# A change to a kernel

A Trainium2 kernel in raw Bass. Each change is traced through the code before it is run; then its result is given, and at the end why.

## The inputs

From the reference program:

~~~python
D_MODEL = 1024
BATCH = 1
SEQ = 256
DEPTH = 1
MEM_LEN = 256
MEM_HEADS = 4
MEM_HEAD_DIM = D_MODEL // MEM_HEADS
A_HEADS = 8
A_HEAD_DIM = 64
A_WIDTH = A_HEADS * A_HEAD_DIM
MOBA_BLOCK = 256
MOBA_TOPK = 3
B_HEADS = 4
B_QK_DIM = 64
B_V_DIM = 2 * B_QK_DIM
B_QK_WIDTH = B_HEADS * 2 * B_QK_DIM
B_WIDTH = B_HEADS * B_V_DIM
MIX_WIDTH = A_WIDTH + B_WIDTH
IN_WIDTH = 3 * A_WIDTH + 2 * B_QK_WIDTH + B_WIDTH
IN_SPLITS = [A_WIDTH, 2 * A_WIDTH, 3 * A_WIDTH, 3 * A_WIDTH + B_QK_WIDTH, 3 * A_WIDTH + 2 * B_QK_WIDTH]
N_ATT_HEADS = A_HEADS + B_HEADS
REL_BUCKETS = 32
REL_MAX_DIST = 128
D_FF = -(-8 * D_MODEL // (3 * 256)) * 256
Q_BLOCK = 128
EPS = 1e-6
NEG_INF = -1e30
DEPTH_2 = 2
HEAD_DIM = 64
ATTN_Q_HEADS = 8
ATTN_KV_HEADS = 2
ATTN_GROUP = ATTN_Q_HEADS // ATTN_KV_HEADS
WINDOW = 128
ATTN_BLOCK = 128
ROPE_THETA = 10000.0
ATTN_WIDTH = ATTN_Q_HEADS * HEAD_DIM
KV_WIDTH = ATTN_KV_HEADS * HEAD_DIM
CONV_WIDTH = D_MODEL // 2
SHORT_CONV_K = 3
GLA_HEADS = 4
def setup_inputs(seed=0):
    out = dict(first_inputs(seed))
    for name, value in second_inputs(seed + 1).items():
        if name != "x":
            out[name + "_2"] = value
    return out
def setup_inputs(seed=0):
    import zlib
    import numpy as np
    out = dict(_drawn_inputs(seed))
    spreads = {}
    factors = {'moba_out_g': 3.037,
     'diff_subln_g': 3.437,
     'cross_norm_g': 8.0,
     'mem_norm_g': 8.0,
     'ffn_norm_g': 3.022,
     'ffn_conv_b_2': 3.083,
     'ple_norm_2': 5.677,
     'hy_q_norm_2': 8.0,
     'hy_k_norm_2': 8.0,
     'gla_gate_bias_2': 2.961,
     'gla_o_norm_2': 3.019,
     'hy_sinks_2': 6.493}
    for name, (base, spread) in spreads.items():
        noise = np.random.default_rng([zlib.crc32(name.encode()), seed]).standard_normal(out[name].shape)
        drawn = base * np.exp(spread * noise) if base else spread * noise
        out[name] = __import__('jax').numpy.asarray(drawn.astype(out[name].dtype))
    for name, factor in factors.items():
        out[name] = (out[name] * factor).astype(out[name].dtype)
    return out
~~~

## The kernel

This version passes the check below. Parts that the changes do not touch are left out, as marked.

~~~python
from contextlib import ExitStack
import math
import numpy as np
import concourse.bass as bass
from concourse import mybir
F32 = mybir.dt.float32
F32R = mybir.dt.float32r
I32 = mybir.dt.int32
U8 = mybir.dt.uint8
ALU = mybir.AluOpType
ACT = mybir.ActivationFunctionType
AX_X = mybir.AxisListType.X
P = 128
T = 256
TT = T // P
DM = 1024
# ... lines 17 to 19 left out
U = 3
# ... lines 21 to 23 left out
EPS = 1e-6
MASKED = -1e30
QK_SCALE = 0.125
LAMBDA_INIT = 0.8 - 0.6 * math.exp(-0.3 * 0)
N_DIST = 384
# ... lines 29 to 34 stand in the diff
          ("ffn_norm_g", 8), ("final_norm_g", 8), ("mix_norm_2", 16), ("ffn_norm_2", 16), ("ple_norm_2", 16),
          ("gla_o_norm_2", 2), ("gla_gate_bias_2", 4), ("hy_conv_w_2", 12), ("hy_q_norm_2", 1), ("hy_k_norm_2", 1)]
PCOL = {}
_n = 0
for _name, _rows in PARAMS:
# ... lines 40 to 42 left out
CONV_COL = N_PARAM
N_CONV = 2 * 3 * 2 * FT
CONVB_COL = CONV_COL + N_CONV
# ... lines 46 to 51 left out
FIRST, COUNT, FIRST_OUT = {}, {}, {}
# ... lines 53 to 61 left out
        self.engine, self.taken, self.sent = engine, {}, {}
        self.per_turn = {}
    def next(self, sem, events=1):
        self.taken[sem] = self.taken.get(sem, 0) + events
        return self.taken[sem]
    def one(self, sem):
        self.sent[sem] = self.sent.get(sem, 0) + 1
        return 1
# ... lines 70 to 98 left out
def program(nc, io, out):
    with ExitStack() as stack:
# ... lines 101 to 114 left out
        A, B = (a_hi, a_lo), (b_hi, b_lo)
        sq = sb("sq", [2, 2 * T])
        sq_sum = sb("sq_sum", [2 * T])
        mean_sq = sb("mean_sq", [2 * T])
        rough = sb("rough", [2 * T])
        newton = sb("newton", [2 * T])
# ... lines 121 to 137 left out
        ones = const[:, C_ONES:C_ONES + P]
# ... lines 139 to 143 left out
        H = place["at"]
        H_SIZE = 52 * 1024
        TR = H + H_SIZE
        assert TR + 20 * 1024 <= nc.sbuf_usable_end, (TR + 20 * 1024, nc.sbuf_usable_end)
        KB = 1024
# ... lines 149 to 193 left out
        hy_att = at("hy_att", TR + 4128 + 4 * KB, [4, T])
# ... lines 195 to 199 left out
        gla = at("gla", H, [24, T])
        gla_v = at("gla_v", H + 24 * KB, [TT, DM])
# ... lines 202 to 205 left out
        gla_w = [at("gla_w0", H + 46 * KB, [4, T]), at("gla_w1", TR + 8 * KB, [4, T])]
        gla_lr = at("gla_lr", H + 50 * KB, [T])
        gla_o = at("gla_o", TR, [8, T])
# ... lines 209 to 211 left out
        G = [stack.enter_context(nc.psum_tensor(f"g{i}", [P, 512], F32)) for i in range(U)]
        D = [stack.enter_context(nc.psum_tensor(f"d{i}", [P, 512], F32)) for i in range(5)]
        STAT = 4
# ... lines 215 to 219 left out
        chunk_done, evicted = sem("chunk_done"), sem("evicted")
        full_dve, full_act = sem("full_dve"), sem("full_act")
        drained_dve, drained_act = sem("drained_dve"), sem("drained_act")
        x_ready, x_gated, x_normed = sem("x_ready"), sem("x_gated"), sem("x_normed")
        x_hi_done, x_split = sem("x_hi_done"), sem("x_split")
        sq_done, sq_added, sq_total, sq_for_pe = sem("sq_done"), sem("sq_added"), sem("sq_total"), sem("sq_for_pe")
        mean_done, rough_done = sem("mean_done"), sem("rough_done")
        max_done, exp_done, probs_done = sem("max_done"), sem("exp_done"), sem("probs_done")
        mixed_ready = sem("mixed_ready")
# ... lines 229 to 234 left out
        lr_scaled, lr_ready, logit_done, soft_done, decay_done, expo_done, level_ready, gla_scores_done, silu_done = (
# ... lines 236 to 241 left out
        act_own, dve_own = sem("act_own"), sem("dve_own")
# ... lines 243 to 251 left out
        def flat(ap):
            return ap.rearrange("p a t -> p (a t)")
        def tile_at(ap, j):
            return flat(ap)[:, bass.ds(j * T, T)]
        def as_tiles(ap, width=T):
            return ap.rearrange("p (f t) -> p f t", t=width)
        def pair_at(ap, j):
# ... lines 259 to 264 stand in the diff
            count = Counts(sp)
            def load(c, slot):
                if reused(c):
                    sp.wait_ge(lo_dve, c - (U - 1))
# ... lines 269 to 288 left out
            sp.wait_ge(drained_act, ATT_HEADS)
            sp.dma_start(bias_dram, bias_rows[:].rearrange("p h c -> p (h c)")).then_inc(bias_stored, 16)
            sp.wait_ge(bias_stored, count.next(bias_stored, 16))
            width = ATT_HEADS * N_DIST
# ... lines 293 to 311 left out
        def _(pe):
# ... lines 313 to 315 left out
            def acquire(b):
                if b in free_at:
                    pe.wait_ge(*free_at[b])
            def fill(b, last, full, drained):
                if last is not None:
                    last.then_inc(full, 1)
                due[drained] = due.get(drained, 0) + 1
                free_at[b] = (drained, due[drained])
                return free_at[b]
            def mm(out, lhsT, rhs, start=True, stop=True):
                return pe.matmul(out, lhsT, rhs, start=start, stop=stop, skip_group_check=True)
            def turn(out, src, n=P):
                return pe.transpose(out, src, ident[0:n, 0:n])
            def chunk(name, j, jm, moving, fresh=False):
                c, n = j + FIRST[name], j + FIRST_OUT[name]
                slot, bank = (FIRST[name] + jm) % U, G[(FIRST_OUT[name] + jm) % U]
                pe.wait_ge(lo_dve, c + 1)
                pe.wait_ge(lo_pool, c + 1)
                if reused(n):
                    pe.wait_ge(evicted, n - (U - 1))
                for k in range(KT):
                    if fresh:
                        pe.wait_ge(x_split, count.next(x_split))
                    for f in range(2):
                        cols = slice(k * 2 * P + f * P, k * 2 * P + (f + 1) * P)
                        to = bank[:, f * T:(f + 1) * T]
                        mm(to, w_hi[:, slot, cols], moving[0][:, k, :], k == 0 and f == 0, False)
                        mm(to, w_hi[:, slot, cols], moving[1][:, k, :], False, False)
                        last = mm(to, w_lo[:, slot, cols], moving[0][:, k, :], False, k == KT - 1)
                last.then_inc(chunk_done, 1)
# ... lines 346 to 378 left out
            for j in range(W_IN_Q):
                chunk("w_in", j, j % U, A, fresh=j == 0)
# ... lines 381 to 383 left out
                if j == 1:
                    pe.wait_ge(got_small, count.next(got_small, 16 * 4))
                    pe.wait_ge(masked_row, count.next(masked_row))
                    for h in range(ATT_HEADS):
                        acquire(h % 4)
                        column = table[0:N_BUCKETS + 1, h:h + 1].broadcast_to([N_BUCKETS + 1, P])
# ... lines 390 to 402 stand in the diff
                    acquire(b)
                    for i, m in enumerate(maps_of(b, t)):
                        half = slice((m % 2) * 64, (m % 2) * 64 + 64)
                        last = mm(D[b][:, i * keys:(i + 1) * keys], q[half, q0 + m // 2, t * P:(t + 1) * P], key(m)[half, 0:keys])
                    fill(b, last, full_dve, drained_dve)
            def weigh_values(heads, values, place_of, per_bank, probs, probs_t):
                turned = {}
                for step in range(heads + 1):
                    if step < heads:
                        b = step % 2
                        acquire(b)
                        for i in range(3):
                            last = turn(D[b][:, i * P:(i + 1) * P], probs[:, step, i * P:(i + 1) * P])
                        turned[step] = fill(b, last, full_act, drained_act)
                    if step >= 1:
# ... lines 418 to 420 left out
                        pe.wait_ge(*turned[h])
# ... lines 422 to 425 left out
                        if h % per_bank == per_bank - 1:
                            fill(b, last, full_act, drained_act)
# ... lines 428 to 431 left out
            def turn_mem_values(j):
                pe.wait_ge(evicted, FIRST_OUT["w_cv"] + j + 1)
# ... lines 434 to 437 left out
                return fill(STAT, last, full_act, drained_act)
            pe.wait_ge(evicted, W_IN_Q)
# ... lines 440 to 448 left out
            pe.wait_ge(evicted, 10)
# ... lines 450 to 452 left out
            pe.wait_ge(sq_for_pe, count.next(sq_for_pe, 2))
# ... lines 454 to 459 left out
            pe.wait_ge(evicted, COUNT["w_in"])
# ... lines 461 to 465 left out
            for b in range(2):
                pe.wait_ge(sq_for_pe, count.next(sq_for_pe))
# ... lines 468 to 477 left out
            for b in range(4):
# ... lines 479 to 484 left out
                fill(b, last, full_dve, drained_dve)
# ... lines 486 to 491 left out
            turned = {}
            for step in range(5):
                if step == 2:
                    mem_v_turned[3] = turn_mem_values(3)
                if step < 4:
# ... lines 497 to 500 left out
                    turned[step] = fill(step % 2, last, full_act, drained_act)
                if step >= 1:
                    h = step - 1
                    b = 2 + h % 2
                    pe.wait_ge(*turned[h])
# ... lines 506 to 511 left out
                    last.then_inc(full_act, 1)
# ... lines 513 to 528 left out
            for i in range(3):
                pe.wait_ge(sq_for_pe, count.next(sq_for_pe))
# ... lines 531 to 535 left out
            for i in range(3):
                pe.wait_ge(qk_normed, count.next(qk_normed))
                acquire(i)
                for f in range(tiles_of[i]):
                    last = mm(D[i][:, f * T:(f + 1) * T], rot_half, hy_qk[:, 2 * i + f, :])
                fill(i, last, full_dve, drained_dve)
            acquire(3)
            for t in range(TT):
                last = turn(D[3][:, t * P:(t + 1) * P], hy[:, 5, t * P:(t + 1) * P])
            hy_v_turned = fill(3, last, full_act, drained_act)
            chunk("hy_in", 5, 5 % U, A)
            pe.wait_ge(qk_rotated, count.next(qk_rotated))
            acquire(STAT)
            pe.wait_ge(*fill(STAT, mm(D[STAT][:, 0:T], swap_half, hy_qk[:, 4, :]), full_act, drained_act))
            def hy_key(m):
# ... lines 551 to 562 stand in the diff
                pe.wait_ge(p_split, count.next(p_split))
                chunk_k(f"proj{layer}", 0, 0, (p_hi, p_lo), 0)
                for b in range(4):
                    fill(b, None, None, drained_dve)
                for j in range(COUNT[f"gate{layer}"]):
                    chunk(f"gate{layer}", j, j % U, moving, fresh=j == 0)
                    if j == 0:
                        norm_sum()
            ffn(1, A)
            embedding(1, B)
            def gla_chunk(j):
                chunk("gla_in", j, j % U, A, fresh=j == 0)
            gla_chunk(0)
# ... lines 576 to 583 left out
            for b in (1, 2):
# ... lines 585 to 588 left out
                fill(b, last, full_dve, drained_dve)
            gla_chunk(2)
            gla_chunk(3)
            def gla_level(i):
                if i == 0:
                    pe.wait_ge(evicted, FIRST_OUT["gla_in"] + 4)
                else:
                    pe.wait_ge(level_ready, count.next(level_ready))
                for t in range(TT):
                    b = (2 * i + t) % 4
                    cols = slice(t * P, (t + 1) * P)
                    acquire(b)
                    for h in range(4):
                        k, q = (gla[:, 4 + h, cols], gla[:, h, cols]) if i == 0 else (gla_w[i % 2][:, h, cols],) * 2
                        last = mm(D[b][:, h * P:(h + 1) * P], k, q)
# ... lines 604 to 620 stand in the diff
                for f in range(2):
                    v = slice((2 * b + f) * P, (2 * b + f + 1) * P)
                    to = D[b][:, f * T:(f + 1) * T]
                    mm(to[:, 0:P], gla_v[:, 0, v], gla_s[:, 0, b, :], f == 0, True)
# ... lines 625 to 637 stand in the diff
            embedding(2, B)
        @block.scalar
        def _(act):
            count = Counts(act)
            count.per_turn = {s: 16 for s in loaded}
            def fn(out, in_, func=ACT.Copy, **kw):
                return act.activation(out, in_, func, **kw)
            def split_hi(c, slot):
# ... lines 646 to 650 left out
                fn(w_hi[:, slot, :], raw[:, slot, :]).then_inc(hi_done, 1)
            def ahead(name, j, jm):
                split_hi(j + (FIRST[name] + AHEAD), (FIRST[name] + jm + AHEAD) % U)
            def out_count(name, j):
                return j + (FIRST_OUT[name] + 1)
            def loop(n, body, peel=3, function=ACT.Copy):
                count.each(n, body, peel, lambda: act.preload_act_table(function))
            def hi_parts(moving, first, src, gains=None):
                for f in range(len(src)):
                    scale = {} if gains is None else {"scale": gains[f]}
                    fn(moving[0][:, first + f, :], src[f], **scale).then_inc(x_hi_done, 1)
            def prep_pair(moving, gain, g0, src, i):
                if moving is not None:
                    hi_parts(moving, 2 * i, [src[:, 2 * i + f, :] for f in range(2)], [pcol(gain, g0 + 2 * i + f) for f in range(2)])
                pair = flat(src[:, 2 * i:2 * i + 2, :])
                if i == 0:
                    fn(sq_sum[:], pair, ACT.Square).then_inc(sq_done, 1)
                else:
                    if i == 3:
                        act.wait_ge(sq_added, count.next(sq_added, 2) - 1)
                    fn(sq[:, i % 2, :], pair, ACT.Square).then_inc(sq_done, 1)
            def prep(ready, moving, gain, g0=0):
                for i in range(KT // 2):
# ... lines 674 to 683 stand in the diff
                    last = fn(s[:, m, cols], s[:, m, cols], ACT.Exp, bias=neg_max[:, t, m:m + 1], accum_out=row_sum[:, t, m:m + 1])
                last.then_inc(exp_done, 1)
            def from_bank(out, in_):
                act.wait_ge(full_act, count.next(full_act))
                fn(out, in_).then_inc(drained_act, count.one(drained_act))
            def weigh_values(heads, per_bank, probs_t, att, after):
                for step in range(heads + 1):
                    if step < heads:
                        from_bank(probs_t[:, step % 4, 0:3 * P], D[step % 2][:, 0:3 * P])
                    if step >= 1 and (step - 1) % per_bank == per_bank - 1:
                        i = (step - 1) // per_bank
                        from_bank(flat(att[:, 2 * i:2 * i + 2, :]), D[2 + i][:])
                        act.wait_ge(drained_act, count.sent[drained_act])
                        after(i)
            def square_of(att):
                def after(i):
                    fn(sq[:, i, :], flat(att[:, 2 * i:2 * i + 2, :]), ACT.Square).then_inc(sq_for_pe, 1)
                return after
            def residual(name, moving, gain, g0=0):
                for j in range(COUNT[name]):
                    ahead(name, j, j % U)
                    act.wait_ge(evicted, out_count(name, j))
# ... lines 706 to 713 left out
            for j in range(W_IN_Q):
# ... lines 715 to 717 left out
                if j == 1:
# ... lines 719 to 721 left out
                    fn(lam_exp[:], lam_dot[:], ACT.Exp).then_inc(lam_exp_done, 1)
# ... lines 723 to 728 left out
            def values_to_tokens(v, f0, banks):
                for t, b in enumerate(banks):
                    from_bank(v[:, t, f0 * P:(f0 + 4) * P], D[b][:])
            def mem_values(j):
                act.wait_ge(full_act, count.next(full_act))
                for t in range(TT):
                    last = fn(mem_v[t][:, j * 2 * P:(j + 1) * 2 * P], D[STAT][:, t * 2 * P:(t + 1) * 2 * P])
                last.then_inc(drained_act, count.one(drained_act))
# ... lines 737 to 756 left out
            for b in range(2):
                rough_rstd(2 * T)
                act.wait_ge(mixed_ready, count.next(mixed_ready))
# ... lines 760 to 772 left out
            for step in range(5):
# ... lines 774 to 777 left out
                if step >= 1:
                    h = step - 1
                    act.wait_ge(full_act, count.next(full_act))
                    hi_parts(A, 2 * h, [D[2 + h % 2][:, d * T:(d + 1) * T] for d in range(2)])
            residual("w_co", B, "ffn_norm_g")
            def hidden_hi(j, jm, ring):
                act.wait_ge(hid_done, count.next(hid_done))
                fn(tile_at(hid_hi, j), ring[:, jm % U, :]).then_inc(hid_hi_done, 1)
# ... lines 786 to 788 left out
            def gated_body(j, jm):
# ... lines 790 to 793 left out
                fn(gate_act[:, jm, :], gate_z[:, jm, :], ACT.Silu).then_inc(act_done, 1)
# ... lines 795 to 801 left out
            fn(cos_t[:], rope_r[:, 1, :], ACT.Sin).then_inc(rope_done, 1)
# ... lines 803 to 805 left out
            def hy_ahead(j):
                ahead("hy_in", j, j % U)
# ... lines 808 to 811 left out
            for i in range(3):
                act.wait_ge(evicted, out_count("hy_in", i))
                tiles = slice(2 * i, min(2 * i + 2, 5))
                fn(flat(hy_rot[:, tiles, :]), flat(hy[:, tiles, :]), ACT.Square).then_inc(sq_for_pe, 1)
            hy_ahead(3)
            for i in range(3):
                rough_rstd((2, 2, 1)[i] * T)
            hy_ahead(4)
            from_bank(flat(hy_v), D[3][:, 0:T])
            hy_ahead(5)
            from_bank(hy_kswap[:], D[STAT][:, 0:T])
            for t, cols in ((1, slice(P, 3 * P)), (0, slice(0, P))):
                act.wait_ge(max_done, count.next(max_done))
                fn(hy_sink[:, t, :], hy_sink[:, t, :], ACT.Exp).then_inc(sink_done, 1)
                for m in range(8):
# ... lines 827 to 836 stand in the diff
            residual("hy_out", A, "ffn_norm_2")
            def conv_ffn(layer, moving, ple_moving):
                name = f"up{layer}"
                def column(base, tap, f, j):
                    return par[:, bass.ds(j + (base + ((layer - 1) * tap[1] + tap[0]) * 2 * FT + f * FT), 1)]
                def gelu(j, jm):
                    act.wait_ge(conv_done, count.next(conv_done))
                    fn(conv_gelu[:, jm % U, :], conv_out[:, jm % U, 0, :], ACT.Gelu).then_inc(act_done, 1)
                def body(j, jm):
# ... lines 846 to 849 left out
                    act.wait_ge(evicted, out_count(name, j))
                    for f in range(2):
                        last = fn(conv_out[:, jm, f, :], conv_in[:, jm, f, 2:2 + T], ACT.Identity,
                                  scale=column(CONV_COL, (2, 3), f, j), bias=column(CONVB_COL, (0, 1), f, j))
# ... lines 854 to 864 left out
                fn(flat(p_hi), flat(p_in)).then_inc(p_hi_done, 1)
# ... lines 866 to 868 left out
                for j in range(COUNT[f"gate{layer}"]):
# ... lines 870 to 872 left out
                    act.wait_ge(evicted, out_count(f"gate{layer}", j))
                    fn(flat(ple_sig[:, j % 2, :, :]), flat(ple_z[:, j % 2, :, :]), ACT.Sigmoid).then_inc(act_done, 1)
# ... lines 875 to 881 left out
            def gla_ahead(j):
                ahead("gla_in", j, j % U)
            def decays(i):
                act.wait_ge(decay_done, count.next(decay_done))
                e = flat((gla_e, gla_z)[i % 2])
                fn(e, e, ACT.Exp, scale=1.0 / 16.0).then_inc(expo_done, 1)
            gla_ahead(0)
            rough_rstd()
            gla_ahead(1)
            act.wait_ge(logit_done, count.next(logit_done))
            fn(flat(gla_e), flat(gla_e), ACT.Exp).then_inc(act_own, count.one(act_own))
            act.wait_ge(act_own, count.sent[act_own])
# ... lines 894 to 923 stand in the diff
        def _(dve):
            count = Counts(dve)
            def mul(out, a, b):
                return dve.tensor_tensor(out, a, b, ALU.mult)
            def add(out, a, b):
                return dve.tensor_tensor(out, a, b, ALU.add)
# ... lines 930 to 941 left out
            def bank_of(name, j, jm):
                dve.wait_ge(chunk_done, j + (FIRST[name] + 1))
                return as_tiles(G[(FIRST_OUT[name] + jm) % U][:])
            def lo_parts(moving, first, src, gains=None):
                for f in range(len(src)):
                    dve.wait_ge(x_hi_done, count.next(x_hi_done))
                    hi, lo = moving[0][:, first + f, :].bitcast(F32), moving[1][:, first + f, :]
                    if gains is None:
                        sub(lo, src[f], hi).then_inc(x_split, 1)
                    else:
                        fused(lo, src[f], gains[f], hi, ALU.mult, ALU.subtract).then_inc(x_split, 1)
            def prep_pair(moving, gain, g0, src, i):
                lo_parts(moving, 2 * i, [src[:, 2 * i + f, :] for f in range(2)], [pcol(gain, g0 + 2 * i + f) for f in range(2)])
            def prep(moving, gain, g0=0, src=x):
                for i in range(KT // 2):
                    prep_pair(moving, gain, g0, src, i)
            def mean(bank, features, width=T):
                dve.wait_ge(full_dve, count.next(full_dve))
                dve.tensor_scalar(mean_sq[:, 0:width], D[bank][:, 0:width], 1.0 / features, EPS, ALU.mult, ALU.add).then_inc(mean_done, count.one(mean_done))
            def refine(to, width=T):
                dve.wait_ge(rough_done, count.next(rough_done))
                m, r, n = mean_sq[:, 0:width], rough[:, 0:width], newton[:, 0:width]
                dve.wait_ge(mean_done, count.sent[mean_done])
                fused(n, m, -0.5, r, ALU.mult, ALU.mult).then_inc(dve_own, count.one(dve_own))
                dve.wait_ge(dve_own, count.sent[dve_own])
                mul(n, n, r).then_inc(dve_own, count.one(dve_own))
                dve.wait_ge(dve_own, count.sent[dve_own])
                fused(to[:, 0:width], n, 1.5, r, ALU.add, ALU.mult).then_inc(dve_own, count.one(dve_own))
                dve.wait_ge(dve_own, count.sent[dve_own])
            def token_norm(to=rstd):
                mean(STAT, DM)
                refine(to)
            def evict(name, j, jm, to, scale=rstd):
                mul(to, bank_of(name, j, jm), over(scale[:], 2)).then_inc(evicted, count.one(evicted))
            def negate_max(s, t, cols, maps=8):
                dve.tensor_reduce(row_max[:, t, 0:maps], s[:, :, cols], AX_X, ALU.max).then_inc(dve_own, count.one(dve_own))
                dve.wait_ge(dve_own, count.sent[dve_own])
                dve.tensor_scalar(neg_max[:, t, 0:maps], row_max[:, t, 0:maps], -1.0, None, ALU.mult).then_inc(max_done, 1)
            def normalise(s, t, cols, width):
                return mul(s[:, :, cols], s[:, :, cols], along(row_rec[:, t, :], width))
            def residual(name, moving, gain, g0=0):
                for j in range(COUNT[name]):
                    ahead(name, j, j % U)
                    pair = x[:, 2 * j:2 * j + 2, :]
                    add(pair, pair, bank_of(name, j, j % U)).then_inc(evicted, count.one(evicted))
                    if j >= 1:
                        prep_pair(moving, gain, g0, x, j - 1)
                dve.wait_ge(evicted, count.sent[evicted])
# ... lines 990 to 1003 left out
            for j in range(W_IN_Q):
                first_chunk(j)
                if j == 1:
# ... lines 1007 to 1009 left out
                    dve.tensor_reduce(lam_dot[:], lam_mul[:], AX_X, ALU.add).then_inc(lam_dots_done, 1)
                    dve.tensor_scalar(subln_g[:], pcol("diff_subln_g"), 1.0 - LAMBDA_INIT, None, ALU.mult).then_inc(dve_own, count.one(dve_own))
# ... lines 1012 to 1019 left out
            def score_tiles(s, bias):
                for t, cols in ((1, TILE1), (0, TILE0)):
                    for b in range(4 if t else 2):
                        maps = maps_of(b, t)
                        dve.wait_ge(full_dve, count.next(full_dve))
                        fused(s[:, maps.start:maps.stop:2, cols], as_tiles(D[b][:], (t + 1) * P), QK_SCALE,
                                        bias(maps, slice(0 if t else P, 2 * P)), ALU.mult, ALU.add).then_inc(drained_dve, count.one(drained_dve))
# ... lines 1027 to 1034 left out
            def reciprocals():
                dve.wait_ge(exp_done, count.next(exp_done, 2))
                dve.reciprocal(row_rec[:], row_sum[:]).then_inc(dve_own, count.one(dve_own))
# ... lines 1038 to 1101 left out
            def down(layer, between=None):
# ... lines 1103 to 1108 left out
                for b in range(4):
# ... lines 1110 to 1113 left out
                    pair = x[:, 2 * b:2 * b + 2, :]
# ... lines 1115 to 1145 left out
            def gated_body(j, jm):
# ... lines 1147 to 1152 left out
                mul(up_z[:, jm, :], z[:, 1, :], rstd[:]).then_inc(evicted, count.one(evicted))
# ... lines 1154 to 1182 left out
            dve.wait_ge(evicted, count.sent[evicted])
            for i in range(3):
                width = (2, 2, 1)[i] * T
# ... lines 1186 to 1205 left out
            add(hy_qk[:], hy_qk[:], hy_rot[:]).then_inc(qk_rotated, 1)
            hy_evict(5)
            for t, cols in score_tiles(hy_scores, lambda maps, c: over(window[:, c], len(maps))):
# ... lines 1209 to 1212 left out
                dve.tensor_scalar(neg_max[:, t, :], row_max[:, t, :], -1.0, None, ALU.mult).then_inc(dve_own, count.one(dve_own))
# ... lines 1214 to 1217 left out
            add(row_sum[:], row_sum[:], hy_sink[:]).then_inc(dve_own, count.one(dve_own))
            dve.wait_ge(dve_own, count.sent[dve_own])
            dve.reciprocal(row_rec[:], row_sum[:]).then_inc(dve_own, count.one(dve_own))
            dve.wait_ge(dve_own, count.sent[dve_own])
# ... lines 1222 to 1228 stand in the diff
            dve.wait_ge(dve_own, count.sent[dve_own])
            for tap in range(3):
                for f in range(4):
                    w = pcol("hy_conv_w_2", tap * 4 + f)
                    src = hy_conv_in[:, f, tap:tap + T]
                    if tap == 0:
                        dve.tensor_scalar(hy_conv[:, f, :], src, w, None, ALU.mult).then_inc(dve_own, count.one(dve_own))
                    else:
                        fused(hy_conv[:, f, :], src, w, hy_conv[:, f, :], ALU.mult, ALU.add).then_inc(dve_own, count.one(dve_own))
                dve.wait_ge(dve_own, count.sent[dve_own])
            for i in range(2):
# ... lines 1240 to 1245 stand in the diff
                name = f"up{layer}"
                def tap_column(tap, f, j):
                    return par[:, bass.ds(j + (CONV_COL + ((layer - 1) * 3 + tap) * 2 * FT + f * FT), 1)]
                def taps(j, jm):
                    m = jm % U
                    dve.wait_ge(tap_done, count.next(tap_done))
                    dve.wait_ge(evicted, j + (FIRST_OUT[name] + 1))
                    for f in range(2):
                        o = conv_out[:, m, f, :]
                        fused(o, conv_in[:, m, f, 1:1 + T], tap_column(1, f, j), o, ALU.mult, ALU.add).then_inc(dve_own, count.one(dve_own))
# ... lines 1256 to 1267 left out
                def body(j, jm):
# ... lines 1269 to 1271 left out
                    mul(conv_in[:, jm, :, 2:2 + T], bank_of(name, j, jm), over(rstd[:], 2)).then_inc(evicted, count.one(evicted))
# ... lines 1273 to 1290 left out
                sub(flat(p_lo), flat(p_in), flat(p_hi).bitcast(F32)).then_inc(p_split, 1)
# ... lines 1292 to 1295 left out
                def finish(j):
                    dve.wait_ge(act_done, count.next(act_done))
                    m, pair = ple_mul[:, j % 2, :, :], x[:, 2 * j:2 * j + 2, :]
                    mul(m, ple_sig[:, j % 2, :, :], as_tiles(D[j][:])).then_inc(drained_dve, count.one(drained_dve))
                    dve.wait_ge(drained_dve, count.sent[drained_dve])
                    add(pair, pair, m).then_inc(x_gated, count.one(x_gated))
# ... lines 1302 to 1316 left out
            def gla_evict(j):
                ahead("gla_in", j, j % U)
                if j == 0:
                    token_norm()
                if j < 2:
                    fused(gla[:, 2 * j:2 * j + 2, :], bank_of("gla_in", j, j % U), float(P) ** -0.5, over(rstd[:], 2),
                                    ALU.mult, ALU.mult).then_inc(evicted, count.one(evicted))
                else:
                    evict("gla_in", j, j % U, gla[:, 2 * j:2 * j + 2, :])
# ... lines 1326 to 1328 left out
            def exponents(i):
# ... lines 1330 to 1346 left out
                add(e4[:, :, 0, :], e4[:, :, 0, :], s4[:, :, 1, 63:64].broadcast_to([P, 4, 64])).then_inc(dve_own, count.one(dve_own))
                dve.tensor_copy(e4[:, :, 2, :], s4[:, :, 2, :]).then_inc(dve_own, count.one(dve_own))
                add(e4[:, :, 3, :], s4[:, :, 3, :], s4[:, :, 2, 63:64].broadcast_to([P, 4, 64])).then_inc(decay_done, 1)
# ... lines 1350 to 1364 left out
            dve.tensor_copy(flat(level_mask), level_mask_f[:]).then_inc(dve_own, count.one(dve_own))
# ... lines 1366 to 1386 left out
            fused(flat(gla_e), flat(gla_z), -1.0, flat(gla_z), ALU.mult, ALU.min).then_inc(logit_done, 1)
            gla_evict(2)
            dve.wait_ge(soft_done, count.next(soft_done))
            fused(flat(gla_z), flat(gla_z), 0.0, flat(gla_e), ALU.min, ALU.subtract).then_inc(dve_own, count.one(dve_own))
            dve.wait_ge(dve_own, count.sent[dve_own])
            dve.tensor_tensor_scan(sums, restart, flat(gla_z), 0.0, ALU.mult, ALU.add).then_inc(dve_own, count.one(dve_own))
            dve.wait_ge(dve_own, count.sent[dve_own])
# ... lines 1394 to 1412 stand in the diff
                for f in range(4):
                    o = gla_o[:, 4 * pair + f, :]
# ... lines 1415 to 1420 stand in the diff
            lo_parts(B, 0, [gla_o[:, f, :] for f in range(8)])
            residual("gla_out", A, "ffn_norm_2", KT)
            conv_ffn(2, B)
        @block.gpsimd
# ... lines 1425 to 1510 left out
def layout(inputs):
# ... lines 1512 to 1521 left out
    up2, gla_w = a["ffn_w_up_2"], a["gla_w_in_2"][0]
# ... lines 1523 to 1557 left out
~~~

## The check

Each version is built for the chip and then run in the instruction-level simulator with its race detector on. The run must end, and the outputs must be finite and agree with the reference within bounds. A version can fail by a data race, a semaphore race, a deadlock, NaN or inf, wrong values, a read of memory that it has not written, or a refusal by the build. The simulator fills memory that was never written with NaN and refuses most reads of bytes that still belong to an earlier tile.

## Change 1, to the kernel above

~~~diff
--- before.py
+++ after.py
@@ -29,6 +29,7 @@
 N_BUCKETS = 32
 ATT_HEADS = 12
 LEVELS = (64, 32, 16, 8, 4, 2, 1)
+VALUE_TILES = ((8, 0), (8, 1), (12, 0), (12, 1))
 C_IDENT, C_ONES, C_HALF, C_ROT, C_SWAP, C_WIN, C_FREQ = 0, 128, 256, 384, 512, 640, 896
 N_CONST = 897
 PARAMS = [("mix_norm_g", 8), ("moba_out_g", 4), ("diff_subln_g", 1), ("cross_norm_g", 8), ("mem_norm_g", 8),
@@ -259,6 +260,8 @@
             return as_tiles(flat(ap)[:, bass.ds(j * 2 * T, 2 * T)])
         def maps_of(b, t):
             return range(b % 2 + 4 * (b // 2), 4 * (b // 2) + (4 if t else 8), 2)
+        def head_squares(b):
+            return sq[:, b, :] if b < 2 else flat(gla_w[1])[:, (b - 2) * 2 * T:(b - 1) * 2 * T]
         block = stack.enter_context(nc.Block())
         @block.sync
         def _(sp):
@@ -390,13 +393,15 @@
                         fill(h % 4, mm(D[h % 4][:, 0:N_DIST], column, onehot[0:N_BUCKETS + 1, :]), full_act, drained_act)
                 if j == 4:
                     norm_sum()
+            def turn_value_tile(src, f0, t, b):
+                acquire(b)
+                for f in range(4):
+                    last = turn(D[b][:, f * P:(f + 1) * P], src[:, f0 + f, t * P:(t + 1) * P])
+                return fill(b, last, full_act, drained_act)
             def turn_values(src, f0, banks):
                 for t, b in enumerate(banks):
-                    acquire(b)
-                    for f in range(4):
-                        last = turn(D[b][:, f * P:(f + 1) * P], src[:, f0 + f, t * P:(t + 1) * P])
-                    last = fill(b, last, full_act, drained_act)
-                return last
+                    turned = turn_value_tile(src, f0, t, b)
+                return turned
             def score_tiles(q, key, q0, t):
                 keys = (t + 1) * P
                 for b in range(4 if t else 2):
@@ -551,12 +556,11 @@
                 return hy_qk[:, 4, :] if m % 2 == m // 4 else hy_kswap[:, :]
             score_tiles(hy_qk, hy_key, 0, 1)
             score_tiles(hy_qk, hy_key, 0, 0)
-            chunk("hy_in", 6, 6 % U, A)
-            chunk("hy_in", 7, 7 % U, A)
+            for j in (6, 7, 8):
+                chunk("hy_in", j, j % U, A)
             pe.wait_ge(probs_done, count.next(probs_done))
             pe.wait_ge(*hy_v_turned)
             weigh_values(8, lambda t, h: hy_v[:, t, (h // 4) * 64:(h // 4 + 1) * 64], half_place, 4, hy_scores, hy_probs_t)
-            chunk("hy_in", 8, 8 % U, A)
             for j in range(COUNT["hy_out"]):
                 chunk("hy_out", j, j % U, B, fresh=j == 0)
             def embedding(layer, moving):
@@ -604,17 +608,21 @@
                     fill(b, last, full_dve, drained_dve)
             gla_level(0)
             gla_chunk(4)
-            for i in range(len(LEVELS)):
-                gla_level(i + 1)
-                gla_chunk(5 + i)
+            gla_chunk(5)
+            for i in range(1, len(LEVELS) + 1):
+                gla_level(i)
+                if i % 2:
+                    gla_chunk(6 + i // 2)
+                if i == 5:
+                    pe.wait_ge(evicted, FIRST_OUT["gla_in"] + 8)
+                if i >= 5:
+                    turn_value_tile(gla, *VALUE_TILES[i - 5], STAT)
             pe.wait_ge(level_ready, count.next(level_ready))
             acquire(0)
             for h in range(4):
                 last = mm(D[0][:, h * P:(h + 1) * P], gla_w[0][:, h, 0:P], gla_w[0][:, h, P:2 * P])
             fill(0, last, full_dve, gla_scores_done)
-            pe.wait_ge(evicted, FIRST_OUT["gla_in"] + 8)
-            turn_values(gla, 8, (1, 2))
-            pe.wait_ge(*turn_values(gla, 12, (3, 1)))
+            pe.wait_ge(*turn_value_tile(gla, *VALUE_TILES[3], STAT))
             pe.wait_ge(gla_scores_done, count.next(gla_scores_done))
             for b in range(4):
                 acquire(b)
@@ -625,13 +633,16 @@
                     mm(to[:, P:T], gla_v[:, 0, v], gla_s[:, 2, b, :], False, False)
                     last = mm(to[:, P:T], gla_v[:, 1, v], gla_s[:, 1, b, :], False, True)
                 fill(b, last, full_act, drained_act)
+            gla_chunk(10)
             for pair in range(2):
                 acquire(pair)
                 for i in range(2):
                     pe.wait_ge(sq_for_pe, count.next(sq_for_pe))
                     for f in range(2):
-                        last = mm(D[pair][:, i * T:(i + 1) * T], ones, sq[:, i, f * T:(f + 1) * T], f == 0 and i == 0, f == 1)
+                        last = mm(D[pair][:, i * T:(i + 1) * T], ones, head_squares(2 * pair + i)[:, f * T:(f + 1) * T],
+                                  f == 0 and i == 0, f == 1)
                 fill(pair, last, full_dve, mean_done)
+            gla_chunk(11)
             for j in range(COUNT["gla_out"]):
                 chunk("gla_out", j, j % U, B, fresh=j == 0)
             ffn(2, A)
@@ -674,10 +685,9 @@
                     act.wait_ge(ready, count.next(ready))
                     prep_pair(moving, gain, g0, x, i)
             def rough_rstd(width=T):
+                act.preload_act_table(ACT.Abs_reciprocal_sqrt)
                 act.wait_ge(mean_done, count.next(mean_done))
-                fn(rough[:, 0:width], mean_sq[:, 0:width], ACT.Ln).then_inc(act_own, count.one(act_own))
-                act.wait_ge(act_own, count.sent[act_own])
-                fn(rough[:, 0:width], rough[:, 0:width], ACT.Exp, scale=-0.5).then_inc(rough_done, 1)
+                fn(rough[:, 0:width], mean_sq[:, 0:width], ACT.Abs_reciprocal_sqrt).then_inc(rough_done, 1)
             def exps(s, t, maps, cols):
                 act.wait_ge(max_done, count.next(max_done))
                 for m in range(maps):
@@ -827,10 +837,9 @@
                     last = fn(hy_scores[:, m, cols], hy_scores[:, m, cols], ACT.Exp, bias=neg_max[:, t, m:m + 1],
                               accum_out=row_sum[:, t, m:m + 1])
                 last.then_inc(exp_done, 1)
-            hy_ahead(6)
-            hy_ahead(7)
+            for j in (6, 7, 8):
+                hy_ahead(j)
             weigh_values(8, 4, hy_probs_t, hy_att, lambda i: hi_parts(B, 2 * i, [hy_att[:, 2 * i + f, :] for f in range(2)]))
-            hy_ahead(8)
             for i in range(2):
                 act.wait_ge(mixed_ready, count.next(mixed_ready))
                 hi_parts(B, 4 + 2 * i, [hy_conv[:, 2 * i + f, :] for f in range(2)])
@@ -894,30 +903,38 @@
             fn(flat(gla_e), flat(gla_e), ACT.Ln, bias=ones[:, 0:1]).then_inc(soft_done, 1)
             gla_ahead(2)
             decays(1)
-            gla_ahead(3)
+            for j in (3, 4, 5):
+                gla_ahead(j)
+            def value_tile(i):
+                f0, t = VALUE_TILES[i]
+                from_bank(gla_v[:, t, (f0 - 8) * P:(f0 - 4) * P], D[STAT][:])
+            def open_gate(i):
+                act.wait_ge(evicted, out_count("gla_in", i))
+                og = flat(gla[:, 2 * i:2 * i + 2, :])
+                return fn(og, og, ACT.Silu)
             for i in range(1, len(LEVELS) + 1):
                 decays(i + 1)
-                gla_ahead(3 + i)
-            gla_ahead(11)
-            for i in range(4):
-                act.wait_ge(evicted, out_count("gla_in", 8 + i))
-                og = flat(gla[:, 16 + 2 * i:18 + 2 * i, :])
-                last = fn(og, og, ACT.Silu)
-            last.then_inc(silu_done, 1)
-            values_to_tokens(gla_v, 0, (1, 2))
-            values_to_tokens(gla_v, 4, (3, 1))
+                if i % 2:
+                    gla_ahead(6 + i // 2)
+                if i >= 5:
+                    value_tile(i - 5)
+            value_tile(3)
+            open_gate(8)
+            open_gate(9).then_inc(silu_done, 1)
             for b in range(4):
                 from_bank(flat(gla_o[:, 2 * b:2 * b + 2, :]), D[b][:])
-                if b < 2:
-                    act.wait_ge(drained_act, count.sent[drained_act])
-                    fn(sq[:, b, :], flat(gla_o[:, 2 * b:2 * b + 2, :]), ACT.Square).then_inc(sq_for_pe, 1)
+                act.wait_ge(drained_act, count.sent[drained_act])
+                fn(head_squares(b), flat(gla_o[:, 2 * b:2 * b + 2, :]), ACT.Square).then_inc(sq_for_pe, 1)
+            gla_ahead(10)
             rough_rstd(2 * T)
-            for b in (2, 3):
-                fn(sq[:, b % 2, :], flat(gla_o[:, 2 * b:2 * b + 2, :]), ACT.Square).then_inc(sq_for_pe, 1)
+            act.wait_ge(mixed_ready, count.next(mixed_ready))
+            hi_parts(B, 0, [gla_o[:, f, :] for f in range(4)])
             rough_rstd(2 * T)
-            for i in range(2):
-                act.wait_ge(mixed_ready, count.next(mixed_ready))
-                hi_parts(B, 4 * i, [gla_o[:, 4 * i + f, :] for f in range(4)])
+            gla_ahead(11)
+            open_gate(10)
+            open_gate(11).then_inc(silu_done, 1)
+            act.wait_ge(mixed_ready, count.next(mixed_ready))
+            hi_parts(B, 4, [gla_o[:, 4 + f, :] for f in range(4)])
             residual("gla_out", A, "ffn_norm_2", KT)
             conv_ffn(2, A, B)
         @block.vector
@@ -1222,7 +1239,6 @@
             normalise(hy_scores, 1, TILE1, 2 * P).then_inc(dve_own, count.one(dve_own))
             normalise(hy_scores, 0, TILE0, P).then_inc(probs_done, 1)
             hy_evict(7)
-            lo_parts(B, 0, [hy_att[:, f, :] for f in range(4)])
             hy_evict(8)
             dve.wait_ge(evicted, count.sent[evicted])
             mul(hy_conv_in[:, :, 2:2 + T], hy[:, 10:14, :], hy[:, 14:18, :]).then_inc(dve_own, count.one(dve_own))
@@ -1240,6 +1256,7 @@
                 tiles = hy_conv[:, 2 * i:2 * i + 2, :]
                 mul(tiles, tiles, hy[:, 6 + 2 * i:8 + 2 * i, :]).then_inc(mixed_ready, count.one(mixed_ready))
             dve.wait_ge(mixed_ready, count.sent[mixed_ready])
+            lo_parts(B, 0, [hy_att[:, f, :] for f in range(4)])
             lo_parts(B, 4, [hy_conv[:, f, :] for f in range(4)])
             residual("hy_out", A, "ffn_norm_2")
             def conv_ffn(layer, ple_moving):
@@ -1394,19 +1411,21 @@
             exponents(1)
             gla_evict(3)
             dve.wait_ge(evicted, count.sent[evicted])
+            evictions = {1: 4, 2: 5, 3: 6, 5: 7, 7: 8}
             for i in range(1, len(LEVELS) + 1):
                 if i > 1:
                     dve.wait_ge(level_ready, count.sent[level_ready])
                 exponents(i + 1)
                 decayed(i)
                 keep_level(i - 1)
-                gla_evict(3 + i)
+                if i in evictions:
+                    gla_evict(evictions[i])
             decayed(len(LEVELS) + 1)
             keep_level(len(LEVELS))
-            gla_evict(11)
+            gla_evict(9)
             dve.wait_ge(full_dve, count.next(full_dve))
             dve.tensor_copy(gla_s[:, 2, :, :], as_tiles(D[0][:], P)).then_inc(gla_scores_done, 1)
-            dve.wait_ge(silu_done, count.next(silu_done))
+            gla_evict(10)
             for pair in range(2):
                 mean(pair, 2 * P, 2 * T)
                 refine(mean_sq, 2 * T)
@@ -1415,6 +1434,9 @@
                     scale = mean_sq[:, (f // 2) * T:(f // 2 + 1) * T]
                     fused(o, o, pcol("gla_o_norm_2", f % 2), scale, ALU.mult, ALU.mult).then_inc(dve_own, count.one(dve_own))
                 dve.wait_ge(dve_own, count.sent[dve_own])
+                if pair == 1:
+                    gla_evict(11)
+                dve.wait_ge(silu_done, count.next(silu_done))
                 o = gla_o[:, 4 * pair:4 * pair + 4, :]
                 mul(o, o, gla[:, 16 + 4 * pair:20 + 4 * pair, :]).then_inc(mixed_ready, count.one(mixed_ready))
             dve.wait_ge(mixed_ready, count.sent[mixed_ready])
~~~

### Trace

1. Hunks in order.
- `VALUE_TILES` and `head_squares` are new. The latter names `sq` for b = 0, 1 and `gla_w[1]` for b = 2, 3.
- PE: `turn_values` is split into `turn_value_tile`.
- PE: hy chunk 8 moves before `weigh_values`.
- PE: the gla chunks are spread over the levels, value tiles go to bank `STAT`, and chunks 10 and 11 move around the head-norm sums.
- ACT: `rough_rstd` becomes one `Abs_reciprocal_sqrt` with a preload, without `act_own`.
- ACT: `hy_ahead(8)` and the gla splits move, silu runs in two halves, and the squares are no longer held back.
- DVE: `lo_parts(B, 0, hy_att)` moves behind the conv, evictions follow a table, and there are two `silu_done` waits.

2. `rough_rstd`. The old Ln and Exp pair became one instruction, so the removed `act_own` wait had only that pair to order. `count.one` and `count.sent` drop together. The function reads `mean_sq`, at least about EPS, so no zero arrives. `refine` computes (1.5 - 0.5·m·r²)·r, one Newton step from about 1/sqrt(m), the same target as exp(-0.5·ln m). The Trainium skill's warning on accuracy names `Rsqrt` and `Reciprocal`, not this member, and the Newton step squares the error. Whether the builder's enum holds the name cannot be read from these lines; it remains a small risk.

3. hy on PE. Does chunk 8 find its bank and weights? `pe.wait_ge(evicted, n - (U - 1))` asks for outputs 0..5, and `hy_evict(5)` precedes the scores. DVE's share of its low part comes from an `ahead` in `hy_evict(8 - AHEAD)`. AHEAD's value is left out; for 1 or 2 that is `hy_evict(7)` or (6), neither of which needs the weigh step. ACT's `hy_ahead(8)` now precedes ACT's weigh loop. With AHEAD 2 it needs chunk 7 finished to free the slot, and PE issues chunk 7 before its weigh. No cycle arises.

4. hy on DVE. The removed early `lo_parts` carried four `x_hi_done` waits, which put the conv after the attention. Also, chunk 8 used to follow PE's weigh, and `hy_evict(8)` waited on it. The conv may now overlap PE reading `hy_scores`, `hy_probs_t`, `hy_v` and ACT writing `hy_att`. Do the conv buffers overlap those? `hy_att` starts at `TR + 4128 + 4 * KB`. 4·(2+256)·4 = 4128 is exactly `hy_conv_in` and 4 KB is exactly `hy_conv`, which suggests those lie at TR and before `hy_att`. The other addresses are in left-out lines; nothing printed overlaps.

5. `x_hi_done` order in hy. ACT gives four increments in weigh, then two per `mixed_ready`. DVE gives both `mixed_ready` increments before its first `lo_parts`, and then takes hi tiles 0..7 in ACT's order. PE's fresh `hy_out` takes k = 0..7 from `x_split` in the same order. This is consistent.

6. gla start. PE: level 0, chunks 4 and 5. ACT after `decays(1)`: aheads 3, 4, 5. Taking AHEAD 2, these split chunks 5, 6, 7 and need chunks 2, 3, 4 done. Chunk 4 on PE follows level 0, which waits for `FIRST_OUT + 4`, given by `gla_evict(3)`. That eviction's low split needs hi 5, ACT's first of the three. The chain ends there. Chunk 5 needs lo 5 from `gla_evict(3)` and evicted 3.

7. gla trips. i = 1: DVE evicts 4, giving lo 6; PE runs level 1 and chunk 6; ACT ahead 6 needs chunk 5. i = 2: evict 5, no chunk. i = 3: PE chunk 7 needs evicted 5 and lo 7, both from earlier trips; DVE evicts 6. i = 5: PE level 5 and chunk 8 (evicted 6), then waits evicted 8. DVE reaches `gla_evict(7)` after `keep_level(4)`, with chunk 7 already done and hi 9 from ACT's ahead 7 at i = 3. So the wait is met without PE going further. i = 7: chunk 9 needs evicted 7 and lo 9; DVE evicts 8. Afterwards `gla_evict(9)` needs hi 11 from ahead 9. With the table {4..8} plus 9, 10, 11 each output is evicted once, in order.

8. Value tiles. Bank 4 is not among the level banks `(2 * i + t) % 4`. PE fills it at i = 5, 6, 7 and once after. ACT drains at the same four points, and `acquire(STAT)` holds each refill until the earlier drain. Tiles 8..15 come from chunks 4..7, all covered by evicted 8. Columns `(f0 - 8) * P` are 0:512 and 512:1024, filling both rows of `gla_v`. The last fill's wait covers all four drains, before PE reads `gla_v`.

9. Earlier writes of `gla_v`. It spans H+24 KB to H+32 KB, behind `gla` (24 KB). It is now written while `exponents` still runs. Could the sums or masks share those bytes? Lines 202-205 are left out. The gap H+32 to H+46 KB is 14 KB, the size of e, the sums and `gla_s` (4+4+6). No overlap is printed.

10. Squares in `gla_w[1]`. The slices are 0:512 and 512:1024 of 4·256. Last reader: level 7, before the `D[b]` fill whose `full_act` ACT waits for; matmuls complete in order. `gla_o` ends at TR+8 KB, where `gla_w1` begins. The final scores use `gla_w[0]`. Rows of the same kind of buffer (`hy_qk`) already multiply with constants, so the operand looks legal. Start is only at i = 0, f = 0; the i = 1 columns find clear bits and overwrite.

11. Tail. PE: value products, chunk 10 (evicted 8, lo 10 from evict 8), sums, chunk 11 (evicted 9). DVE: score copy, `gla_evict(10)`, whose low split waits for ACT's `gla_ahead(10)`. ACT reaches that after four banks and silu of 8 and 9, needing evicted 10 from `gla_evict(9)`, before the score copy. This closes. Pair 0: `silu_done` 1 covers tiles 16..19, so `mixed_ready` 1 frees ACT for hi and the second `rough_rstd`. Pair 1: `gla_evict(11)` needs ACT's `gla_ahead(11)`, which follows that `rough_rstd`; its `rough_done` was already taken by `refine`. Then ACT's `open_gate(11)` gets evicted 12 and raises `silu_done` to 2. No cycle.

12. Reuse in the tail. `mean(1)` rewrites `mean_sq` after `dve.wait_ge(dve_own, ...)` for pair 0's scaling; ACT's first read ended at `rough_done`. ACT rewrites `rough` only after `mean_done` from `mean(1)`, later than `refine`'s last wait. ACT's hi reads `gla_o` 0..3 while DVE alters 4..7. The eight `x_hi_done` increments match `range(8)`. PE's chunks read A while B is filled.

13. The Pool queue's code is left out and unchanged; nothing printed shows it depending on the moved order. Weighing: no printed line gives a fault. The riskiest new access is the conv overlapping the attention, supported by the 4128 + 4 KB spacing, along with early `gla_v`; the square in `gla_w[1]` is closed by `act.wait_ge(full_act, ...)`. The forecast is that it passes, with hidden overlays and the new function as what could still spoil it.

Verdict before the run: it passes the check (chance of passing: 75 in 100).

### Result

The version passed the check.

## Why change 1 passed

A near version failed with a data race:

~~~text
RaceCondition: Single-core race (core 0)
READ(gla_o_139) without proper synchronization with prior op WRITE(gla_o_139) which is Activation instruction #553, but this READ is only synchronized with Activation instructions through #552.
Prior Instruction I-8510 : ACT Activation wait:S[full_act]>=63 out=[dt.float32@gla_o_139_set+1024:[[2048, 128], [1, 512]]] in=[dt.float32@d2_set:[[512, 128], [1, 512]], 0, 1, 0] func=ActivationFunctionType.Copy  update:S[drained_act]++1
Current Instruction I-8516 : ACT Activation out=[dt.float32@sq_57_set:[[1024, 128], [1, 512]]] in=[dt.float32@gla_o_139_set+1024:[[2048, 128], [1, 512]], 0, 1, 0] func=ActivationFunctionType.Square  update:S[sq_for_pe]++1
~~~

From that version to this one (the hunks that bear on the fault; 13 others are left out):

~~~diff
--- before.py
+++ after.py
@@ -260,4 +261,6 @@
         def maps_of(b, t):
             return range(b % 2 + 4 * (b // 2), 4 * (b // 2) + (4 if t else 8), 2)
+        def head_squares(b):
+            return sq[:, b, :] if b < 2 else flat(gla_w[1])[:, (b - 2) * 2 * T:(b - 1) * 2 * T]
         block = stack.enter_context(nc.Block())
         @block.sync
@@ -631,6 +640,8 @@
                     pe.wait_ge(sq_for_pe, count.next(sq_for_pe))
                     for f in range(2):
-                        last = mm(D[pair][:, i * T:(i + 1) * T], ones, sq[:, i, f * T:(f + 1) * T], f == 0 and i == 0, f == 1)
+                        last = mm(D[pair][:, i * T:(i + 1) * T], ones, head_squares(2 * pair + i)[:, f * T:(f + 1) * T],
+                                  f == 0 and i == 0, f == 1)
                 fill(pair, last, full_dve, mean_done)
+            gla_chunk(11)
             for j in range(COUNT["gla_out"]):
                 chunk("gla_out", j, j % U, B, fresh=j == 0)
@@ -675,7 +686,7 @@
                     prep_pair(moving, gain, g0, x, i)
             def rough_rstd(width=T):
-                act.preload_act_table(ACT.Sqrt)
+                act.preload_act_table(ACT.Abs_reciprocal_sqrt)
                 act.wait_ge(mean_done, count.next(mean_done))
-                fn(rough[:, 0:width], rough[:, 0:width], ACT.Sqrt).then_inc(rough_done, 1)
+                fn(rough[:, 0:width], mean_sq[:, 0:width], ACT.Abs_reciprocal_sqrt).then_inc(rough_done, 1)
             def exps(s, t, maps, cols):
                 act.wait_ge(max_done, count.next(max_done))
@@ -894,28 +904,36 @@
             gla_ahead(2)
             decays(1)
-            gla_ahead(3)
+            for j in (3, 4, 5):
+                gla_ahead(j)
+            def value_tile(i):
+                f0, t = VALUE_TILES[i]
+                from_bank(gla_v[:, t, (f0 - 8) * P:(f0 - 4) * P], D[STAT][:])
+            def open_gate(i):
+                act.wait_ge(evicted, out_count("gla_in", i))
+                og = flat(gla[:, 2 * i:2 * i + 2, :])
+                return fn(og, og, ACT.Silu)
             for i in range(1, len(LEVELS) + 1):
                 decays(i + 1)
-                gla_ahead(3 + i)
-            gla_ahead(11)
-            for i in range(4):
-                act.wait_ge(evicted, out_count("gla_in", 8 + i))
-                og = flat(gla[:, 16 + 2 * i:18 + 2 * i, :])
-                last = fn(og, og, ACT.Silu)
-            last.then_inc(silu_done, 1)
-            values_to_tokens(gla_v, 0, (1, 2))
-            values_to_tokens(gla_v, 4, (3, 1))
+                if i % 2:
+                    gla_ahead(6 + i // 2)
+                if i >= 5:
+                    value_tile(i - 5)
+            value_tile(3)
+            open_gate(8)
+            open_gate(9).then_inc(silu_done, 1)
             for b in range(4):
                 from_bank(flat(gla_o[:, 2 * b:2 * b + 2, :]), D[b][:])
-                if b < 2:
-                    act.wait_ge(drained_act, count.sent[drained_act])
-                    fn(sq[:, b, :], flat(gla_o[:, 2 * b:2 * b + 2, :]), ACT.Square).then_inc(sq_for_pe, 1)
+                act.wait_ge(drained_act, count.sent[drained_act])
+                fn(head_squares(b), flat(gla_o[:, 2 * b:2 * b + 2, :]), ACT.Square).then_inc(sq_for_pe, 1)
+            gla_ahead(10)
             rough_rstd(2 * T)
-            for b in (2, 3):
-                fn(sq[:, b % 2, :], flat(gla_o[:, 2 * b:2 * b + 2, :]), ACT.Square).then_inc(sq_for_pe, 1)
+            act.wait_ge(mixed_ready, count.next(mixed_ready))
+            hi_parts(B, 0, [gla_o[:, f, :] for f in range(4)])
             rough_rstd(2 * T)
-            for i in range(2):
-                act.wait_ge(mixed_ready, count.next(mixed_ready))
-                hi_parts(B, 4 * i, [gla_o[:, 4 * i + f, :] for f in range(4)])
+            gla_ahead(11)
+            open_gate(10)
+            open_gate(11).then_inc(silu_done, 1)
+            act.wait_ge(mixed_ready, count.next(mixed_ready))
+            hi_parts(B, 4, [gla_o[:, 4 + f, :] for f in range(4)])
             residual("gla_out", A, "ffn_norm_2", KT)
             conv_ffn(2, A, B)
~~~

The easiest place to break was ACT reading back what ACT had just copied. `from_bank(flat(gla_o[...]), D[b][:])` writes two tiles and the `Square` then reads them. In this version each of the four squares stands behind `act.wait_ge(drained_act, count.sent[drained_act])`, which waits for that copy's own increment.

The near version kept that wait only under `if b < 2`. Its message names the pair: the copy of `D[2]` into `gla_o` at offset 1024 (2·2·256, so b = 2) and the later square into `sq`, ordered only through #552. #552 is likely the square of b = 1, reached through `sq_for_pe`, PE, DVE and `mean_done`.

Its `rough_rstd` held a single `Sqrt`. The kernel before this change had the same unguarded squares, but its `rough_rstd` waited on `act_own` for the `Ln`, which was issued after the copies; that wait likely ordered them. This change drops it too. `head_squares` gives b = 2 and 3 space of their own in `gla_w[1]`, so all four squares can follow their copies.

The rule, that order on one engine's queue does not order a read after a write, comes from the message. The Trainium skill measures stale same-engine reads, mainly on VectorE. No chip run is shown.

The trace in hindsight. The forecast was right. Steps 6, 7 and 11 decided the order without deadlock, and their counts hold if AHEAD is 2, as step 6 took it. Step 2 is false: "the removed `act_own` wait had only that pair to order". In the earlier kernel it also ordered the copies of `D[2]` and `D[3]` before the `for b in (2, 3)` squares. Step 10 checked the `gla_w[1]` bytes but not the `drained_act` wait before each square, so the main risk was not closed. The result settles for this check the enum name, the conv and early `gla_v` overlays, and the operand in `gla_w[1]`. Steps 3 and 6 assumed AHEAD, steps 4 and 9 left-out addresses, step 10 the operand's kind and step 13 the Pool code.

To carry over. When a helper loses an internal same-engine wait, list every earlier write on that engine which callers read after it, and find the wait that now covers each.
